# A change to a kernel

A Trainium2 kernel in Tile. Each change is traced through the code before it is run; then its result is given, and at the end why.

## The inputs

From the reference program:

~~~python
D_MODEL = 1024
BATCH = 1
SEQ = 512
DEPTH = 2
GRID_W = 64
ROPE_THETA = 10000.0
EPS = 1e-6
Q_BLOCK = 128
MLA_HEADS = 8
MLA_Q_LORA = 256
MLA_KV_LORA = 128
MLA_NOPE = 64
MLA_ROPE = 32
MLA_V = 64
MLA_QK = MLA_NOPE + MLA_ROPE
GQA_HEADS = 8
GQA_KV_HEADS = 2
GQA_HEAD_DIM = 64
POOL_WINDOWS = (2, 4, 8, 16)
POOL_GROUPS = 4
POOL_GROUP = 128
POOL_WIDTH = POOL_GROUPS * POOL_GROUP
N_BRANCH = 3
MLA_OUT = MLA_HEADS * MLA_V
GQA_OUT = GQA_HEADS * GQA_HEAD_DIM
D_FF = 2816
CONV_W = 3
IN_SIZES = (MLA_Q_LORA, MLA_KV_LORA, MLA_ROPE,
            GQA_HEADS * GQA_HEAD_DIM, GQA_KV_HEADS * GQA_HEAD_DIM, GQA_KV_HEADS * GQA_HEAD_DIM,
            POOL_WIDTH, N_BRANCH * D_MODEL)
IN_WIDTH = (MLA_Q_LORA + MLA_KV_LORA + MLA_ROPE
            + (GQA_HEADS + 2 * GQA_KV_HEADS) * GQA_HEAD_DIM
            + POOL_WIDTH + N_BRANCH * D_MODEL)
kernel_name = 'hybrid_mla_gqa_pool_convffn_encoder'
_drawn_inputs = setup_inputs
def setup_inputs(seed: int = 0) -> dict:
    key = jax.random.key(seed)
    ks = jax.random.split(key, 24)
    f32 = jnp.float32
    def dense(k, shape, fan_in):
        return jax.random.normal(k, shape, f32) * (fan_in ** -0.5)
    def gain(k, shape):
        return 1.0 + 0.1 * jax.random.normal(k, shape, f32)
    L = DEPTH
    conv_center = jnp.zeros((CONV_W, 1), f32).at[CONV_W // 2].set(1.0)
    return {
        'x': jax.random.normal(ks[0], (BATCH, SEQ, D_MODEL), f32),
        'attn_norm_g': gain(ks[1], (L, D_MODEL)),
        'w_in': dense(ks[2], (L, D_MODEL, IN_WIDTH), D_MODEL),
        'mla_q_norm_g': gain(ks[3], (L, MLA_Q_LORA)),
        'mla_w_uq': dense(ks[4], (L, MLA_Q_LORA, MLA_HEADS * MLA_QK), MLA_Q_LORA),
        'mla_kv_norm_g': gain(ks[5], (L, MLA_KV_LORA)),
        'mla_w_ukv': dense(ks[6], (L, MLA_KV_LORA, MLA_HEADS * (MLA_NOPE + MLA_V)), MLA_KV_LORA),
        'mla_q_head_g': gain(ks[7], (L, MLA_QK)),
        'mla_k_head_g': gain(ks[8], (L, MLA_QK)),
        'gqa_q_head_g': gain(ks[9], (L, GQA_HEAD_DIM)),
        'gqa_k_head_g': gain(ks[10], (L, GQA_HEAD_DIM)),
        'pool_w': dense(ks[11], (L, POOL_GROUPS, POOL_GROUP, POOL_GROUP), POOL_GROUP),
        'pool_scale': gain(ks[12], (L, POOL_WIDTH)),
        'w_branch_mla': dense(ks[13], (L, MLA_OUT, D_MODEL), MLA_OUT),
        'w_branch_gqa': dense(ks[14], (L, GQA_OUT, D_MODEL), GQA_OUT),
        'w_branch_pool': dense(ks[15], (L, POOL_WIDTH, D_MODEL), POOL_WIDTH),
        'w_out': dense(ks[16], (L, D_MODEL, D_MODEL), D_MODEL),
        'ffn_norm_g': gain(ks[17], (L, D_MODEL)),
        'ffn_w_up': dense(ks[18], (L, D_MODEL, 2 * D_FF), D_MODEL),
        'ffn_conv_w': conv_center[None] + 0.3 * jax.random.normal(ks[19], (L, CONV_W, 2 * D_FF), f32),
        'ffn_conv_b': 0.01 * jax.random.normal(ks[20], (L, 2 * D_FF), f32),
        'ffn_w_down': dense(ks[21], (L, D_FF, D_MODEL), D_FF),
    }
def setup_inputs(seed=0):
    import zlib
    import numpy as np
    out = dict(_drawn_inputs(seed))
    spreads = {}
    factors = {'mla_q_norm_g': 7.654,
     'mla_kv_norm_g': 4.207,
     'mla_q_head_g': 6.963,
     'mla_k_head_g': 6.554,
     'gqa_q_head_g': 8.0,
     'gqa_k_head_g': 8.0,
     'ffn_conv_b': 5.543}
    for name, (base, spread) in spreads.items():
        noise = np.random.default_rng([zlib.crc32(name.encode()), seed]).standard_normal(out[name].shape)
        drawn = base * np.exp(spread * noise) if base else spread * noise
        out[name] = __import__('jax').numpy.asarray(drawn.astype(out[name].dtype))
    for name, factor in factors.items():
        out[name] = (out[name] * factor).astype(out[name].dtype)
    return out
~~~

## The kernel

This version passes the check below. Parts that the changes do not touch are left out, as marked.

~~~python
import heapq
from contextlib import ExitStack
import numpy as np
import concourse.bass as bass
import concourse.tile as tile
from concourse import mybir
from concourse._compat import with_exitstack
F32 = mybir.dt.float32
F32R = mybir.dt.float32r
I32 = mybir.dt.int32
AF = mybir.ActivationFunctionType
ALU = mybir.AluOpType
AX = mybir.AxisListType
PSUM = bass.MemoryType.PSUM
P = 128
T = 512
D = 1024
KC = D // P
# ... lines 19 to 30 left out
SOONER = {1: 3 * KC, 0: 6 * KC}
# ... lines 32 to 35 left out
LA = 3
END = object()
OUT_ORDER = [(0, 0), (1, 0), (0, 1), (1, 1)] + [(m, h) for m in range(2, KC) for h in range(2)]
RSQRT_BITS = 1597463007.0
# ... lines 40 to 46 stand in the diff
C_BIAS = 0.2
PRM_AG, PRM_FG, PRM_PS, PRM_CQ, PRM_CKV = 0, 8, 16, 20, 22
PRM_W0 = 23
PRM_W1 = PRM_W0 + 2 * FC
PRM_W2 = PRM_W1 + 2 * FC
# ... lines 52 to 56 left out
def _order(br):
    r, lag = [], LAG[br]
    for m in range(KC + lag):
        r += [(k, pos.index(m)) for k, b, pos in EXTRA if b == br and m in pos]
        if m < KC:
# ... lines 62 to 66 left out
UNITS = {"g": KC, "b": 4, "q": 4, "n": 2, "v": 2}
def _widths():
    r = [384] * KC + [T] * 8 + [T] * KC + [288] * 4 + [T] + [288] * 4
    for br in (2, 1, 0):
        late = []
        for k, _ in _order(br):
# ... lines 73 to 100 left out
        for _ in self.gen:
            raise AssertionError("more units than said")
class Clock:
    SEM = 0.15
    def __init__(self):
        self.now, self.n, self.heap, self.busy = 0.0, 0, [], False
        self.fin, self.free, self.ready = 0.0, {}, {}
        self.source = self.last = None
    def at(self, dt, fn):
        heapq.heappush(self.heap, (self.now + dt, self.n, fn))
        self.n += 1
    def took(self, engine, cost):
        start = self.now + (0.0 if self.source is None else 0.13 if self.source == engine else self.SEM)
        self.free[engine] = max(start, self.free.get(engine, 0.0)) + cost
        self.last = engine
        self.fin = max(self.fin, self.free[engine])
    def pop(self):
        t, _, fn = heapq.heappop(self.heap)
        keep, self.now = self.now, t
        busy, self.busy = self.busy, True
        self.fin = t
        fn()
        self.busy = busy
        self.now = keep
    def to(self, t):
# ... lines 126 to 129 left out
        self.now = max(t, self.now)
# ... lines 131 to 139 left out
    def chain(self, *steps, after=0.2):
        def go(n, source=None):
            if n == len(steps):
                return
            keys, fn = steps[n] if isinstance(steps[n], tuple) else ((), steps[n])
            late = [self.ready.get(k, self.now + 0.5) for k in keys]
            if late and max(late) > self.now:
                self.at(max(late) - self.now, lambda: go(n))
                return
            self.fin, self.source, self.last = self.now, source, None
            fn()
            source, self.source = self.last, None
            self.at(max(0.0, self.fin - self.now), lambda: go(n + 1, source))
        self.at(after, lambda: go(0))
# ... lines 154 to 156 left out
class Engine:
    TABLE = {AF.Exp: 2, AF.Tanh: 2, AF.Silu: 3}
    def __init__(self, ck, eng, kind):
        self.ck, self.eng, self.kind, self.table = ck, eng, kind, 0
# ... lines 161 to 165 left out
    def activation(self, out, in_, func, **k):
        t = self.TABLE.get(func)
        if t and t != self.table and not (t == 2 and func is AF.Tanh and self.table == 3):
            self.table = t
            self.ck.took(self.kind, 1.28)
        self._count(out, 0.00084, 0.09 + 0.09 * (len(k) > 0))
        return self.eng.activation(out, in_, func, **k)
    def _two(self, out, *a):
        self._count(out, *((0.14, 0.1) if ALU.pow in a else (0.002145, 0.127) if self.kind == "Pool" else (0.00105, 0.07)))
    def tensor_tensor(self, out, *a):
        self._two(out, *a)
        return self.eng.tensor_tensor(out, *a)
    def scalar_tensor_tensor(self, out, *a):
        self._two(out)
        return self.eng.scalar_tensor_tensor(out, *a)
# ... lines 181 to 192 left out
    def transpose(self, out, in_):
        self._two(out)
        return self.eng.transpose(out, in_)
    def memset(self, out, v):
# ... lines 197 to 203 stand in the diff
    at, need, done, chain = ck.at, ck.need, ck.done, ck.chain
    V, A, G = Engine(ck, nc.vector, "DVE"), Engine(ck, nc.scalar, "ACT"), Engine(ck, nc.gpsimd, "Pool")
    PE, SY = nc.tensor, nc.sync
    cp = ctx.enter_context(tc.tile_pool(name="cp", bufs=1))
    rawp = ctx.enter_context(tc.tile_pool(name="rawp", bufs=RAW))
    hlp = ctx.enter_context(tc.tile_pool(name="hlp", bufs=LA + 3))
    sp = ctx.enter_context(tc.tile_pool(name="sp", bufs=NSLOT))
    wp = ctx.enter_context(tc.tile_pool(name="wp", bufs=NWIDE))
    sm = ctx.enter_context(tc.tile_pool(name="sm", bufs=2))
    pp = ctx.enter_context(tc.tile_pool(name="pp", bufs=1, space=PSUM))
    dp = ctx.enter_context(tc.tile_pool(name="dp", bufs=1, space=bass.MemoryType.DRAM))
    uid = [0]
    def slot(name, dt=F32):
        uid[0] += 1
        t = sp.tile([P, SLOT], dt, tag="s", name=f"{name}_{uid[0]}")
        return t
    def wide(name):
        uid[0] += 1
        return wp.tile([P, WIDE], F32, tag="w", name=f"{name}_{uid[0]}")
    def small(name, shape, dt=F32, bufs=2):
        uid[0] += 1
        t = sm.tile(shape, dt, tag=name, name=f"{name}_{uid[0]}", bufs=bufs)
        return t
    nbank = {"acc": 2, "S": 1, "ST": 2, "AV": 2, "mi": 1}
    banks = {k: [0.0] * n for k, n in nbank.items()}
    def ps(tag):
        while not banks[tag]:
            ck.pop()
        ck.to(heapq.heappop(banks[tag]))
        uid[0] += 1
        t = pp.tile([P, T], F32, tag=tag, name=f"ps_{tag}_{uid[0]}", bufs=nbank[tag])
        return t
# ... lines 236 to 240 left out
    def free(tag):
        heapq.heappush(banks[tag], ck.fin + ck.SEM)
    def f(ap):
        return ap.bitcast(F32)
# ... lines 245 to 250 left out
        t = slot("raw") if i < KC else rawp.tile([P, 1024], F32, tag="raw", name=f"raw{i}")
# ... lines 252 to 254 left out
    def w_split():
# ... lines 256 to 261 left out
        lo = hlp.tile([P, T], F32R, tag="wl", name=f"wl{j}")
        ck.fin = ck.now
# ... lines 264 to 268 left out
        ck.free[e.kind] = max(ck.free.get(e.kind, 0.0), ck.fin + ck.SEM)
# ... lines 270 to 275 left out
    def pick(bias, t=0.0):
# ... lines 277 to 291 left out
    def mm(o, lhsT, rhs, start, stop):
        PE.matmul(o, lhsT=lhsT, rhs=rhs, start=start, stop=stop)
        ck.to(ck.now + max(0.107, rhs.shape[-1] / 2370.0))
    def turn(o, src):
        PE.transpose(o, src, ident)
        ck.to(ck.now + 0.107)
    def mm3(o, lh, ll, rh, rl, start, stop):
        mm(o, lh, rh, start, False)
        mm(o, lh, rl, False, False)
        mm(o, ll, rh, False, stop)
    XM = cp.tile([P, KC, T], F32, tag="XM", name="XM")
    HH = cp.tile([P, KC, T], F32R, tag="HH", name="HH")
    HL = cp.tile([P, KC, T], F32R, tag="HL", name="HL")
    unit = cp.tile([P, P], F32R, tag="unit", name="unit")
    C = cp.tile([P, NCST], F32, tag="C", name="C")
    xsp = dp.tile([KC, P, T], F32, tag="xsp", name="xsp")
# ... lines 308 to 314 stand in the diff
        t = cp.tile([P, NPRM], F32, tag=f"prm{l}", name=f"prm{l}")
        prms.append(t)
    def split(hi, lo, src, scale=None, eng=None):
        steps = []
        if scale is None:
            steps.append(lambda: A.activation(hi, src, AF.Copy))
            steps.append(lambda: (eng or V).tensor_tensor(lo, src, f(hi), ALU.subtract))
        else:
            steps.append(lambda: A.activation(hi, src, AF.Copy, scale=scale))
            steps.append(lambda: V.scalar_tensor_tensor(lo, src, scale, f(hi), ALU.mult, ALU.subtract))
        return steps
    def norm_steps(gen, kc, g, sq):
        xk = XM[:, kc, :]
        hh, hl = HH[:, kc, :], HL[:, kc, :]
        t = sq if kc == 0 or sq is None else slot("sqt")
        def hi():
            A.activation(hh, xk, AF.Copy, scale=g)
            if sq is not None:
                A.activation(t[:, :T], xk, AF.Square)
        def lo():
            V.scalar_tensor_tensor(hl, xk, g, f(hh), ALU.mult, ALU.subtract)
            done("H", gen, kc)
        def add():
            if kc > 0:
                G.tensor_tensor(sq[:, :T], sq[:, :T], t[:, :T], ALU.add)
            done("sq", gen, kc)
        return [hi, lo, add]
# ... lines 342 to 371 left out
    def norm_finish(gen, out, force=False):
        if gen not in parts or not (force or ck.ready.get(("prt", gen), 1e9) + D_SUM <= ck.now):
            return
        need(("prt", gen))
        s2 = ps("S")
        mm(s2[:, :16], C[:, C_GRP:C_GRP + P], parts.pop(gen), True, True)
        a, a4 = small("fac", [P, 16]), small("fac4", [P, 16])
        rt, rbc = out["rt"], out["rbc"] = small("rt", [P, 4]), slot("rbc")
        def mean():
            V.tensor_scalar(a, s2[:, :16], 1.0 / D, EPS, ALU.mult, ALU.add)
            free("S")
        def tokens():
            V.tensor_tensor(a4, a, C[:, C_SEL:C_SEL + 16], ALU.mult)
            V.tensor_reduce(rt, a4.rearrange("p (b g) -> p b g", g=4), AX.X, ALU.add)
            done("rt", gen)
        def rows():
            V.transpose(rbc[:, :T].rearrange("p (j r) -> p j r", r=32), bc(a.unsqueeze(2), [P, 16, 32]))
            done("rbc", gen)
        chain(mean, lambda: G.tensor_tensor(a, a, bc(mhalf, [P, 16]), ALU.pow), tokens, rows, after=0.3)
# ... lines 391 to 401 left out
    def bc(ap, shape):
        return ap.to_broadcast(shape)
    def rope_steps(dst, src, cs, sn, shape, half, eng2, eng=None):
        hold = []
        def parts():
# ... lines 407 to 416 left out
            if dst is not src:
                eng2.tensor_tensor(dst, src, cs, ALU.mult)
        def add():
            if dst is src:
# ... lines 421 to 423 left out
    def layer(l, sq, xsrc):
        pr = prms[l]
        G1, G2 = 2 * l, 2 * l + 1
        def col(i):
            return pr[:, i:i + 1]
        gt = slot("gb")
        at(0.5 if l else 8.0, lambda: SY.dma_start(gt[:, :512], gb[l].partition_broadcast(P)))
        tabs = [slot("tabg"), slot("tabg")]
# ... lines 432 to 437 stand in the diff
            V.tensor_scalar(gt[:, 256:384], gt[:, 256:384], 96.0 ** -0.5, None, ALU.mult)
            for tb, o in zip(tabs, (0, 128)):
                for i, c0 in ((0, C_CG), (1, C_SG)):
                    G.tensor_tensor(
                        tb[:, 256 * i:256 * i + 256].rearrange("p (b f) -> p b f", b=4),
                        C[:, c0:c0 + 256].rearrange("p (b f) -> p b f", b=4),
                        bc(gt[:, None, o + 64 * i:o + 64 * i + 64], [P, 4, 64]), ALU.mult)
            for n, (o, c0) in enumerate(((256 + 64, C_CM), (352, C_SM), (384 + 64, C_CM), (480, C_SM))):
                G.tensor_tensor(
                    tabm[:, 128 * n:128 * n + 128].rearrange("p (b f) -> p b f", b=4),
                    C[:, c0:c0 + 128].rearrange("p (b f) -> p b f", b=4),
                    bc(gt[:, None, o:o + 32], [P, 4, 32]), ALU.mult)
        if l:
            at(8.0, tables)
        else:
            chain(([("rt", G1)], tables), after=20.0)
        def tok_major(banks, wd, between=None):
            for kc in range(KC):
# ... lines 456 to 458 left out
                need(("H", G1, kc))
                if st["use"] == 1:
                    for n, (x_, w_) in enumerate(((HH, wh), (HL, wh), (HH, wl))):
                        for b in range(4):
                            mm(banks[b][:, :wd], x_[:, kc, b * P:b * P + P], w_[:, :wd], n == 0, False)
# ... lines 464 to 480 left out
        nrm = {}
# ... lines 482 to 489 left out
        ssr = small("ssr", [P, 40])
# ... lines 491 to 509 left out
        def pool_steps(g, acc, tag):
# ... lines 511 to 521 left out
            def window(step):
# ... lines 523 to 526 left out
                (G if g >= 2 else V).tensor_tensor(nx[:, c0:c1], wins[-1][:, i0[0]:i0[1]], wins[-1][:, i1[0]:i1[1]],
                                                   ALU.add)
                wins.append(nx)
            def mix():
# ... lines 531 to 533 left out
                V.scalar_tensor_tensor(cur[:, 8:520], cur[:, 8:520], 1.0 / WINDOWS[g], p[:, 8:520],
                                       ALU.mult, ALU.subtract)
# ... lines 536 to 539 left out
                chain(*tail, after=ck.fin - ck.now)
            st_ = [([("rbc", G1)], evac)]
            step = 2
            while step <= WINDOWS[g]:
                st_.append(lambda step=step: window(step))
                step *= 2
            return st_ + [mix]
        ptags = ("AV", "AV", "mi", "S")
# ... lines 548 to 554 stand in the diff
            d = dp.tile([4, P, 384], F32, tag=f"dl{l}", name=f"dl{l}")
            trs, tos = [], []
            def turn_block(b):
                trs.append(slot("tr"))
                V.transpose(trs[b][:, :384], mx[b][:, :384])
            def put(b):
                SY.dma_start(d[b], trs[b][:, :384])
                ck.fin = ck.now + (D_OUT if b == 3 else 0.1)
            def get(j):
                to = slot("tf")
                src = d.rearrange("b (i f) (c t) -> c f (b i) t", i=4, t=32)
                for c in range(4):
                    SY.dma_start(to[32 * c:32 * c + 32, :T].rearrange("f (g t) -> f g t", t=32), src[4 * j + c])
                chain(*split(lat[j][0][:, :T], lat[j][1][:, :T], to[:, :T], col(PRM_CQ + j)),
                      lambda: done("latT", l, j), after=D_LAT)
                ck.fin = ck.now + 1.5
# ... lines 571 to 573 left out
            chain(*steps, *[lambda j=j: get(j) for j in (2, 0, 1)], after=0.1)
        chain(([("lat", l, 0)], lat_turn))
        qtags = ("AV", "AV", "mi", "ST")
        gqb = [ps(t) for t in qtags]
        VG, KAB = [], []
        vg0 = small("vg0", [P, 4, 2])
        for b in range(4):
            v = slot("vg", F32R)
            VG.append((v[:, 0:256].rearrange("p (h f) -> p h f", f=P), vg0[:, b]))
        for j in range(2):
            KAB.append((slot("ka", F32R), slot("kb", F32R)))
# ... lines 585 to 592 stand in the diff
        def gq_square(b):
            j = slot("gqs")
            A.activation(j[:, :T], gqb[b], AF.Square, scale=rtok(b))
            def sums():
                V.tensor_reduce(ssr[:, 8 * b:8 * b + 8], j[:, :T].rearrange("p (h f) -> p h f", f=64),
                                AX.X, ALU.add)
                done("gqs", l, b)
            chain(([("rop", l, min(b + 1, 3))], sums), after=ck.fin - ck.now + 0.1)
        def gq_rope(b):
            q, o = (t.rearrange("p (h f) -> p h f", f=64) for t in (gqb[b], gqo[b][:, :T]))
            cs = bc(tabs[0][:, None, 64 * b:64 * b + 64], [P, 8, 64])
            sn = bc(tabs[0][:, None, 256 + 64 * b:320 + 64 * b], [P, 8, 64])
            parts, add = rope_steps(o, q, cs, sn, [P, 8, 64], 32, V, G)
            parts()
            free(qtags[b])
# ... lines 608 to 614 stand in the diff
        def gq_norm(b):
            o = gqo[b][:, :T].rearrange("p (h f) -> p h f", f=64)
            G.tensor_tensor(o, o, bc(ssr[:, 8 * b:8 * b + 8].unsqueeze(2), [P, 8, 64]), ALU.mult)
            done("gqn", l, b)
        chain(*[lambda b=b: gq_square(b) for b in range(4)])
        chain(*[lambda b=b: gq_rope(b) for b in range(4)])
        chain(([("gqs", l, b) for b in range(4)], gq_mean), *rsqrt_steps(ssr[:, 0:32], 32, ("ssr", l)), gq_token,
              *[([("gqr", l, b), ("gkn", l)], lambda b=b: gq_norm(b)) for b in range(4)])
        opool = {}
        def pool_product():
            wh, wl = wnext()
            for g, tag in enumerate(qtags):
                need(("mix", l, g))
                acc = ps(tag)
# ... lines 629 to 632 left out
                chain(*split(oh[:, :T], ol[:, :T], acc, col(PRM_PS + g)),
                      lambda g=g, tag=tag: (free(tag), done("op", l, g)))
        ktags = ("acc", "acc", "S", "ST")
        kvb = [ps(t) for t in ktags]
        tok_major(kvb, 288, pool_product)
        gkn, kj, gk1 = slot("gkn"), slot("kj"), slot("gk1")
        krt = small("krt", [P, 4, 32], bufs=1)
# ... lines 640 to 656 left out
        def kv_evac(b):
# ... lines 658 to 661 left out
            def lo():
# ... lines 663 to 670 left out
        def gk_turn():
            kT = ps("S")
            for b in range(4):
                turn(kT[:, b * P:b * P + P], gk1[:, b * P:b * P + P])
            def hi():
                for j in range(2):
                    ka, kb = KAB[j]
# ... lines 678 to 680 left out
            def lo():
                for j in range(2):
                    ka, kb = KAB[j]
# ... lines 684 to 689 left out
        def gates(br, okey, odst, mode):
# ... lines 691 to 700 left out
            def branch(m):
# ... lines 702 to 717 left out
                def fin():
# ... lines 719 to 724 left out
                else:
                    mh, ml = slot("mgh", F32R), slot("mgl", F32R)
                    merged[m] = (mh, ml)
                    chain(product, add, *split(mh[:, :T], ml[:, :T], XM[:, m, :]), fin)
            extra, tick, when = None, 0, None
            for k, m in _order(br):
# ... lines 731 to 735 left out
                while more:
                    n = tick - first
                    if extra and (tick % 2 == 0 if when == "q" else k == "g" and n in ((2, 6) if when == "n" else (3,))):
                        if next(extra, END) is END:
# ... lines 740 to 742 left out
                    more = next(work, END) is not END
                    yield
        mla_make = {}
        VM = {}
# ... lines 747 to 753 stand in the diff
        def make_q(g):
            ws = (wnext(), wnext())
            for b in range(4):
                if b:
                    yield
                bs = slice(b * P, b * P + P)
                acc = ps("acc")
# ... lines 761 to 765 left out
            if g == 1:
                chain(([("ssq", l, i, b) for i in range(2) for b in range(4)],
                       lambda: G.tensor_scalar(ss[:, 0], ss[:, 0], 1.0 / 96, EPS, ALU.mult, ALU.add)),
                      *rsqrt_steps(ss[:, 0].rearrange("p g b c -> p (g b c)"), 32, ("ssmq", l), G),
                      *[z for i in range(2) for z in q_norm(i)])
        def q_out(g, b, acc):
            j = slot("mqs")
            def copies():
                copy(MQ[g][:, b].rearrange("p h f -> p (h f)"), acc[:, :384])
                free("acc")
            def sums():
                V.tensor_reduce(ss[:, 0, g, b], j[:, :384].rearrange("p (h f) -> p h f", f=96), AX.X, ALU.add)
                done("ssq", l, g, b)
            chain(copies, lambda: A.activation(j[:, :384], MQ[g][:, b].rearrange("p h f -> p (h f)"), AF.Square), sums)
        def q_norm(g):
# ... lines 781 to 784 left out
            def scale(p):
# ... lines 786 to 793 left out
        def make_n(g):
# ... lines 795 to 812 left out
            def sums():
# ... lines 814 to 823 left out
        def n_out(g, p, acc):
# ... lines 825 to 829 left out
            def sums():
# ... lines 831 to 844 left out
        def make_v(g):
# ... lines 846 to 848 left out
            for p in range(2):
                if p:
                    yield
                acc = ps("acc")
                two_blocks(acc, lh, ll, wh, wl, p)
                v_out(g, p, acc)
        def v_out(g, p, acc):
            vs = []
            for i in range(2):
# ... lines 858 to 860 left out
                G.memset(f(vh[:, :, 64:65]), 1.0)
# ... lines 862 to 864 left out
            def hi():
                for vh, _, src in vs:
                    copy(vh[:, :, 0:64], src)
            def lo():
                for vh, v0, src in vs:
                    V.tensor_tensor(vh[:, :, 65:P], src[:, :, 1:64], f(vh[:, :, 1:64]), ALU.subtract)
                for vh, v0, src in vs:
                    V.tensor_tensor(v0, src[:, :, 0], f(vh[:, :, 0]), ALU.subtract)
                free("acc")
                done("vm", l, 2 * p, g)
                done("vm", l, 2 * p + 1, g)
# ... lines 876 to 882 stand in the diff
            o = tr[:, :P * n].rearrange("p (j b t) -> p b j t", j=n, b=4)
            def turn_blocks():
                for b0, nb, src in srcs:
                    V.transpose(o[:, b0:b0 + nb], src.rearrange("p b (j f) -> p b j f", f=32))
            def put():
                SY.dma_start(d, tr[:, :P * n])
                ck.fin = ck.now + D_OUT
            def get():
# ... lines 891 to 907 stand in the diff
                if gqa:
                    return t_pair(h) if h % 2 == 0 else None
                s = hs.setdefault(h, {})
                need(("tq", l, h))
# ... lines 912 to 921 stand in the diff
                    tp = turned.pop(("tp", h))[:, :T]
                else:
                    tp = ps("mi")
                    for b in range(4):
                        need(("gqn", l, b))
                        turn(tp[:, b * P:b * P + P], gqo[b][:, :P])
                need(("kab", l))
                steps = []
                for i in range(2):
                    s = hs[h + i] = {}
# ... lines 932 to 937 stand in the diff
                        (G if h else V).tensor_tensor(qa[other, :T], tp[own], f(qa[own, :T]), ALU.subtract)
                        if i == 1 and h == 0:
                            free("mi")
                        A.activation(qb[0:64, :T], qa[own, :T], AF.Copy)
                        done(*key("q", h + i))
                    steps.append((hi, lo))
                chain(steps[0][0], steps[1][0], steps[0][1], steps[1][1])
            def go_turn(h):
                if not gqa:
                    mla_turn("tq", h)
                    mla_turn("tk", h)
                elif h in (2, 4, 6):
                    chain(([("gqn", l, b) for b in range(4)], lambda: None),
                          *block_turn("tp", h, [(b, 1, gqo[b][:, None, 64 * h:64 * h + P]) for b in range(4)], 4),
                          after=0.0)
            def t_k(h):
                if gqa:
                    return
                s = hs.setdefault(h, {})
                need(("tk", l, h))
# ... lines 958 to 968 stand in the diff
                s = hs[h]
                need(key("q", h))
# ... lines 971 to 987 stand in the diff
                if not gqa:
                    need(key("kl", h))
                tag = soonest("ST", "mi")
                sc = ps(tag)
# ... lines 992 to 1002 stand in the diff
                    A.activation(sc, sc, AF.Exp)
                def hi():
                    copy(ph[:, :T], sc)
                    done(*key("ph", h, k))
                def lo():
                    V.tensor_tensor(pl[:, :T], sc, f(ph[:, :T]), ALU.subtract)
                    done(*key("pl", h, k))
                def rest():
                    if k == 0:
                        s["t"] = slot("vt", F32R)
                        A.activation(s["t"][:, :T], sc, AF.Copy, scale=vals(h, k)[1])
                    else:
                        t = s["t"][:, :T]
                        V.scalar_tensor_tensor(t, sc, vals(h, k)[1], f(t),
                                               ALU.mult, ALU.add)
                    free(tag)
                    if k == 3:
                        done(*key("t", h))
                chain(ex, hi, lo, ([("vg", l, k) if gqa else ("vm", l, k, h // 4)], rest))
            def vals(h, k):
                if gqa:
# ... lines 1024 to 1029 left out
            def av_hi(h, k):
                s = hs[h]
                need(key("ph", h, k))
                if k == 0:
                    s["av"] = ps("AV")
                mm(s["av"], vals(h, k)[0], s["p", k][0][:, :T], k == 0, False)
            def av_lo(h, k):
                s = hs[h]
                need(key("pl", h, k))
                mm(s["av"], vals(h, k)[0], s.pop(("p", k))[1][:, :T], False, False)
            def av_rest(h):
                s = hs[h]
                need(key("t", h))
                mm(s["av"], unit, s["t"][:, :T], False, True)
                o_out(h)
            def o_out(h):
# ... lines 1046 to 1048 left out
                raw, sums = ot
                js = slice(64 * (h % 2), 64 * (h % 2) + 64)
                def in_order(o, src):
                    if not gqa or h > 1:
                        o = o.rearrange("p (b i t) -> p i b t", b=4, i=4)
                        src = src.rearrange("p (i b t) -> p i b t", b=4, i=4)
                    A.activation(o, src, AF.Copy)
                def copies():
                    in_order(sums[js, :T], s["av"][64:128])
                    in_order(raw[js, :T], s["av"][0:64])
# ... lines 1059 to 1065 stand in the diff
                    G.tensor_tensor(raw[:, :T], raw[:, :T], sums[:, :T], ALU.add)
                steps = [copies]
                if h % 2 == 1:
                    oh, ol = slot("oh", F32R), slot("ol", F32R)
                    odst[h // 2] = (oh, ol)
                    turned, inv = slot("otr"), small("oinv", [P, 16])
                    steps += [lambda: V.transpose(turned[:, :T], sums[:, :T]),
                              lambda: V.reciprocal(inv, turned[:, :T].rearrange("p (b f) -> p b f", f=32)[:, :, 0])]
                    steps += [add, lambda: (A.activation(inv[32:64], inv[0:32], AF.Copy),
                                            A.activation(inv[96:128], inv[64:96], AF.Copy))]
                    steps += [lambda: V.transpose(sums[:, :T].rearrange("p (b f) -> p b f", f=32),
                                                  bc(inv.unsqueeze(2), [P, 16, 32]))]
                    steps += [lambda: (V if h == 7 else G).tensor_tensor(raw[:, :T], raw[:, :T], sums[:, :T], ALU.mult),
                              *split(oh[:, :T], ol[:, :T], raw[:, :T], eng=V if h == 7 else G),
# ... lines 1080 to 1082 left out
            tt, tq, tk, s0, ds, ah, al, end = PLAN[kind]
            for h in range(8):
                p0 = 4.0 * (h - 1)
                plan += [(p0 + tq, t_q, (h,)), (p0 + tk, t_k, (h,))]
                if h > gqa:
# ... lines 1088 to 1126 left out
        rest = {br: Filler(gates(br, *a), units(br)) for br, a in ((1, ("og", ogqa, "add")), (0, ("om", omla, "last")))}
# ... lines 1128 to 1156 left out
        sq = slot("sq")
# ... lines 1158 to 1175 left out
        fin = {}
        def up_evac(c, part, acc, tag):
            ci = c + part * FC
            u, a = slot("u"), slot("a")
            def scale():
                V.tensor_tensor(u[:, :T], acc, fin["rbc"][:, :T], ALU.mult)
                free(tag)
            steps = [
                ([("rbc", G2)], scale),
                lambda: A.activation(a[:, :T], u[:, :T], AF.Identity, bias=col(PRM_B + ci),
                                     scale=col(PRM_W1 + ci)),
# ... lines 1187 to 1215 left out
        sq = None if last else slot("sq")
        idx, tail = 0, []
        two = [ps(t) for t in ("mi", "S")] if last else None
# ... lines 1219 to 1225 left out
        for m in range(KC):
            tag = tags[m % 3]
            acc = ps(tag)
            for kc in range(FC):
# ... lines 1230 to 1234 left out
                if not (last and m == KC - 1):
# ... lines 1236 to 1248 left out
            def resid(m=m, acc=acc, tag=tag):
                V.tensor_tensor(XM[:, m, :], acc, XM[:, m, :], ALU.add)
                free(tag)
                SY.dma_start(out[m] if last else xsp[m], XM[:, m, :])
            steps = [resid]
            if not last:
                steps += norm_steps(G2 + 1, m, prms[l + 1][:, PRM_AG + m:PRM_AG + m + 1], sq)
            chain(*steps)
        return sq
    sq = slot("sq")
    nc.scalar.dma_start(prms[0][:, :PRM_W0], prm[0][:, :PRM_W0])
    warm = small("warm", [P, 1], bufs=1)
    ones = slot("ones", F32R)[:, :P]
# ... lines 1262 to 1272 stand in the diff
    for _ in range(8):
        PE.matmul(idle, lhsT=ones, rhs=ones[:, None, :].to_broadcast([P, 4, P]), start=True, stop=True)
    free("mi")
    for kc in range(KC):
        SY.dma_start(XM[:, kc, :], x[kc])
        w_dma()
    SY.dma_start(C, cst)
    SY.dma_start(prms[0][:, PRM_W0:], prm[0][:, PRM_W0:])
    for l in range(1, L):
# ... lines 1282 to 1299 stand in the diff
    ck.drain()
    assert st["use"] == len(pieces), st
def _blocks(wm, kcs):
    n = wm.shape[1]
# ... lines 1304 to 1306 left out
def _pack_weights(i):
    res = []
    for l in range(L):
        cq, ckv, kr, gq, gk, gv, pool, gate = np.split(
            i["w_in"][l], np.cumsum([256, 128, 32, 512, 128, 128, 512]), axis=1)
        def rows(*parts):
            wm = np.concatenate(parts, axis=1)
            return [wm[kc * P:kc * P + P] for kc in range(KC)]
        res += rows(cq, ckv)
        for g in range(4):
            res += _cut(_blocks(pool[:, g * P:g * P + P], KC))
# ... lines 1318 to 1348 left out
    for (sl, _, _), a in zip(pieces, res):
        slots[sl].append(a)
    return np.concatenate([np.concatenate(a, axis=1).reshape(-1) for a in slots])
def _pack_params(i):
# ... lines 1353 to 1357 left out
    prm = np.concatenate([cols(i["attn_norm_g"]), cols(i["ffn_norm_g"]), cols(i["pool_scale"]),
# ... lines 1359 to 1367 left out
def _tables(rot):
# ... lines 1369 to 1371 left out
    ang = np.concatenate([(t // GRID_W).astype(np.float32)[:, None] * inv,
                          (t % GRID_W).astype(np.float32)[:, None] * inv], axis=1).astype(np.float64)
    c, s = np.cos(ang), np.sin(ang)
    def tok(a):
        return a.astype(np.float32).reshape(4, P, rot).transpose(1, 0, 2).reshape(P, 4 * rot)
    return tok(np.concatenate([c, c], axis=1)), tok(np.concatenate([-s, s], axis=1))
def _constants():
    cg, sg = _tables(64)
    cm, sm = _tables(32)
    t = np.arange(T)
    edge = []
    for w in WINDOWS:
        cnt = np.clip(t + w - w // 2, 0, T) - np.clip(t - w // 2, 0, T)
        r = w / cnt
        edge += [r[:8], r[-8:]]
    edge = np.broadcast_to(np.concatenate(edge).astype(np.float32), (P, 64))
    p = np.arange(P)
    group = (p[:, None] % 32 == p[None, :] % 32).astype(np.float32)
    sel = (p[:, None] // 32 == np.arange(16)[None, :] % 4).astype(np.float32)
    return np.concatenate([np.eye(P, dtype=np.float32), cg, sg, cm, sm, edge, group, sel], axis=1)
def kernel(**inputs):
    import concourse.bacc as bacc
    from concourse.bass_utils import run_bass_kernel_spmd
    i = {k: np.asarray(v) for k, v in inputs.items()}
    prm, gbv = _pack_params(i)
    arrays = {
        "x": np.ascontiguousarray(i["x"][0].T).reshape(KC, P, T),
        "w": _pack_weights(i),
# ... lines 1400 to 1405 stand in the diff
           for n, a in arrays.items()}
    aps["out"] = nc.dram_tensor("out", (KC, P, T), F32, kind="ExternalOutput").ap()
    with tile.TileContext(nc) as tc:
        trunk(tc, **aps)
    r = run_bass_kernel_spmd(nc, [arrays], core_ids=[0])
    y = r.results[0]["out"]
    return np.ascontiguousarray(y.reshape(D, T).T)[None]
~~~

## The check

Each version is built for the chip and then run in the instruction-level simulator with its race detector on. The run must end, and the outputs must be finite and agree with the reference within bounds. A version can fail by a data race, a semaphore race, a deadlock, NaN or inf, wrong values, a read of memory that it has not written, or a refusal by the build. The simulator fills memory that was never written with NaN and refuses most reads of bytes that still belong to an earlier tile. Tile gives a tile its slot at its first write; tiles of one tag take their slots in the order in which the code first writes them, while other ready work may be reordered; a deadlock over slots is found when the kernel is built.

## Change 1, to the kernel above

~~~diff
--- before.py
+++ after.py
@@ -40,7 +40,7 @@
 SLACK = 35
 PLAN = {"gqa": (-4.2, -1.0, -0.2, 0.0, 0.65, 2.411, 4.57, 32.003),
         "mla": (-6.2, -2.9, -1.0, 0.1, 0.64, 1.678, 1.82, 35.5)}
-D_ROW, D_OUT, D_IN, D_LAT = 3.4, 3.2, 4.0, 6.0
+D_OUT, D_IN, D_LAT = 3.2, 4.0, 6.0
 D_FREE, D_SUM = 0.8, 2.0
 REST = 0.4
 W_BIAS = 2.54
@@ -197,7 +197,7 @@
         self._count(out, 0.0003, 0.06)
         return self.eng.memset(out, v)
 @with_exitstack
-def trunk(ctx: ExitStack, tc: tile.TileContext, x, w, prm, gb, cst, out):
+def trunk(ctx: ExitStack, tc: tile.TileContext, x, w, prm, gb, cst, pad, out):
     nc = tc.nc
     ctx.enter_context(tc.manual_schedule())
     ck = Clock()
@@ -308,7 +308,6 @@
     ident = C[:, C_ID:C_ID + P]
     mhalf = cp.tile([P, 1], F32, tag="mhalf", name="mhalf")
     eps = cp.tile([P, 1], F32, tag="eps", name="eps")
-    mask = cp.tile([P, 1], F32, tag="mask", name="mask")
     MQ, MK = [[cp.tile([P, 4, 4, 96], F32, tag=f"{n}{g}", name=f"{n}{g}") for g in range(2)] for n in ("MQ", "MK")]
     prms = []
     for l in range(L):
@@ -432,6 +431,7 @@
         tabm = slot("tabm")
         gcol = small("gcol", [P, 1], bufs=1)
         def tables():
+            V.memset(gcol, 1.0)
             V.tensor_tensor(gcol[0:96], pr[0:96, PRM_MQ:PRM_MQ + 1], pr[0:96, PRM_MQ + 1:PRM_MQ + 2], ALU.mult)
             V.tensor_scalar(gcol[0:64], gcol[0:64], 96.0 ** -0.5, None, ALU.mult)
             V.tensor_scalar(gt[:, 0:128], gt[:, 0:128], 64.0 ** -0.5, None, ALU.mult)
@@ -548,7 +548,7 @@
         for g in range(4):
             acc = ps(ptags[g])
             for n, _ in enumerate(feat_major(acc, G1)):
-                norm_finish(G1, nrm, g == 1 and n == 7)
+                norm_finish(G1, nrm, g == 2 and n == 4)
             chain(*pool_steps(g, acc, ptags[g]))
         lat = [(slot("cth", F32R), slot("ctl", F32R)) for _ in range(3)]
         def lat_turn():
@@ -585,8 +585,11 @@
         def set_ones():
             for vh, _ in VG:
                 V.memset(f(vh[:, :, 64:65]), 1.0)
+        def set_keys():
             for _, kb in KAB:
-                V.memset(f(kb[64:65, :T]), 1.0)
+                G.memset(f(kb[64:P, :T]), 0.0)
+                G.memset(f(kb[64:65, :T]), 1.0)
+        at(0.5, set_keys)
         at(14.0, set_ones)
         tok_major(gqb, T)
         gqo = [slot("gqr") for _ in range(4)]
@@ -608,7 +611,7 @@
             done("rop", l, b)
             chain(add, lambda: done("gqr", l, b), after=ck.fin - ck.now)
         def gq_mean():
-            V.scalar_tensor_tensor(ssr[:, 0:32], ssr[:, 0:32], 1.0 / 64, bc(eps, [P, 32]), ALU.mult, ALU.add)
+            A.activation(ssr[:, 0:32], ssr[:, 0:32], AF.Identity, bias=eps, scale=1.0 / 64)
         def gq_token():
             s_ = ssr[:, 0:32].rearrange("p (b h) -> p b h", b=4)
             V.tensor_tensor(s_, s_, bc(nrm["rt"].unsqueeze(2), [P, 4, 8]), ALU.mult)
@@ -747,7 +750,7 @@
         vm0 = small("vm0", [P, 4, 8])
         ss = small("ssm", [P, 2, 2, 4, 4])
         krr = small("krr", [P, 4, 32], bufs=1)
-        kj_ = small("kj", [P, 4, 32], bufs=1)
+        kj_ = slot("kj2")[:, :P].rearrange("p (b f) -> p b f", b=4)
         kss = small("kss", [P, 4], bufs=1)
         def rotary():
             G.tensor_tensor(kj_, krt, krt, ALU.mult)
@@ -876,7 +879,7 @@
             chain(hi, lo)
         mla_make.update(q=make_q, n=make_n, v=make_v)
         turned = {}
-        def block_turn(what, h, srcs, n):
+        def block_turn(what, h, srcs, n, rest=None):
             tr, to = slot("tr"), slot("tf")
             turned[what, h] = to
             d = dp.tile([P, P * n], F32, tag=f"d{what}{l}{h}", name=f"d{what}{l}{h}")
@@ -891,17 +894,18 @@
                 for j in range(n):
                     SY.dma_start(to[32 * j:32 * j + 32, :T].rearrange("f (i c) -> f i c", i=4),
                                  d.rearrange("(i f) (j c) -> j f i c", i=4, j=n)[j])
+                if rest is not None:
+                    SY.dma_start(to[32 * n:P, :T], rest)
                 ck.fin = ck.now + D_IN
                 done(what, l, h)
             return turn_blocks, put, get
         def mla_turn(what, h):
-            m = (MQ if what == "tq" else MK)[h // 4]
+            m, rest = (MQ[h // 4], pad[0]) if what == "tq" else (MK[h // 4], pad[1])
             chain(([("mq" if what == "tq" else "mk", l, h // 4)], lambda: None),
-                  *block_turn(what, h, [(0, 4, m[:, :, h % 4, :])], 3), after=0.0)
+                  *block_turn(what, h, [(0, 4, m[:, :, h % 4, :])], 3, rest), after=0.0)
         def attention(kind, fill, okey, odst):
             gqa = kind == "gqa"
             hs, ot = {}, []
-            kd = P if gqa else 96
             def key(*k):
                 return (kind, l) + k
             def t_q(h):
@@ -912,10 +916,10 @@
                 qf = turned.pop(("tq", h))
                 qa, qb = s["qa"], s["qb"] = slot("qa", F32R), slot("qb", F32R)
                 def lo():
-                    G.tensor_tensor(qb[0:96, :T], qf[0:96, :T], f(qa[0:96, :T]), ALU.subtract)
+                    G.tensor_tensor(qb[:, :T], qf[:, :T], f(qa[:, :T]), ALU.subtract)
                     done(*key("q", h))
-                chain(lambda: A.activation(qf[0:96, :T], qf[0:96, :T], AF.Copy, scale=gcol[0:96]),
-                      lambda: A.activation(qa[0:96, :T], qf[0:96, :T], AF.Copy), lo, after=0.0)
+                chain(lambda: A.activation(qf[:, :T], qf[:, :T], AF.Copy, scale=gcol),
+                      lambda: A.activation(qa[:, :T], qf[:, :T], AF.Copy), lo, after=0.0)
             def t_pair(h):
                 if h:
                     need(("tp", l, h))
@@ -932,6 +936,7 @@
                     s["ka"], s["kb"] = KAB[h // 4]
                     qa, qb = s["qa"], s["qb"] = slot("qa", F32R), slot("qb", F32R)
                     own, other = slice(64 * i, 64 * i + 64), slice(64 - 64 * i, P - 64 * i)
+                    G.memset(f(qb[64:P, :T]), 0.0)
                     def hi(qa=qa, own=own):
                         A.activation(qa[own, :T], tp[own], AF.Copy)
                     def lo(i=i, qa=qa, qb=qb, own=own, other=other):
@@ -958,11 +963,10 @@
                 kf = turned.pop(("tk", h))
                 ka, kb = s["ka"], s["kb"] = slot("kh", F32R), slot("kl", F32R)
                 def hi():
-                    G.memset(f(ka[96:97, :T]), 1.0)
-                    A.activation(ka[0:96, :T], kf[0:96, :T], AF.Copy)
+                    A.activation(ka[:, :T], kf[:, :T], AF.Copy)
                     done(*key("kh", h))
                 def lo():
-                    G.tensor_tensor(kb[0:96, :T], kf[0:96, :T], f(ka[0:96, :T]), ALU.subtract)
+                    G.tensor_tensor(kb[:, :T], kf[:, :T], f(ka[:, :T]), ALU.subtract)
                     done(*key("kl", h))
                 chain(hi, lo, after=0.0)
             def s_max(h, b):
@@ -971,17 +975,25 @@
                 if not gqa:
                     need(key("kh", h))
                 if b == 0:
-                    s["nm"] = small("nm", [P, 4], F32R)
+                    s["nm"] = small("nm", [P, 4])
                 sc = ps("S")
-                mm(sc, s["qa"][0:kd, b:T:4], s["ka"][0:kd, :T], True, True)
+                mm(sc, s["qa"][:, b * P:b * P + P], s["ka"][:, :T], True, True)
                 def red():
                     V.tensor_reduce(s["nm"][:, b:b + 1], sc, AX.X, ALU.max, negate=True)
                     free("S")
+                nmt = small("nmt", [P, P], bufs=1) if b == 3 else None
+                def lie():
+                    V.transpose(nmt.rearrange("p (b t) -> p b t", t=32), bc(s["nm"].unsqueeze(2), [P, 4, 32]))
                 def row():
-                    nc.scalar.dma_start(f((s["qb"][64:65] if gqa else s["qa"][96:97])[:, :T]), f(s["nm"]))
-                    ck.fin = ck.now + D_ROW
+                    o = (s["qb"][64:96] if gqa else s["qa"][96:P])[:, :T].rearrange("p (b g t) -> p b g t", b=4, t=32)
+                    for g in range(4):
+                        n = nmt[32 * g:32 * g + 32].rearrange("p (b t) -> p b t", t=32)
+                        if g < 2:
+                            A.activation(o[:, :, g], n, AF.Copy)
+                        else:
+                            G.tensor_tensor(o[:, :, g], n, bc(f(unit[32 * g:32 * g + 32, 0:1].unsqueeze(2)), [32, 4, 32]), ALU.mult)
                     done(*key("m", h))
-                chain(red, *[row] * (b == 3))
+                chain(red, *[lie, row] * (b == 3))
             def probs(h, k):
                 s = hs[h]
                 need(key("m", h), key("q", h))
@@ -992,11 +1004,11 @@
                 kb_ = slice(k * P, k * P + P)
                 if gqa:
                     mm(sc, s["ka"][:, kb_], s["qa"][:, :T], True, False)
-                    mm(sc, s["kb"][0:65, kb_], s["qb"][0:65, :T], False, True)
+                    mm(sc, s["kb"][:, kb_], s["qb"][:, :T], False, True)
                 else:
-                    mm(sc, s["kb"][0:96, kb_], s["qa"][0:96, :T], True, False)
-                    mm(sc, s["ka"][0:96, kb_], s["qb"][0:96, :T], False, False)
-                    mm(sc, s["ka"][0:97, kb_], s["qa"][0:97, :T], False, True)
+                    mm(sc, s["kb"][:, kb_], s["qa"][:, :T], True, False)
+                    mm(sc, s["ka"][:, kb_], s["qb"][:, :T], False, False)
+                    mm(sc, s["ka"][:, kb_], s["qa"][:, :T], False, True)
                 ph, pl = slot("ph", F32R), slot("pl", F32R)
                 s["p", k] = (ph, pl)
                 def ex():
@@ -1059,7 +1071,7 @@
                     free("AV")
                 def add():
                     if h == 7:
-                        V.scalar_tensor_tensor(raw[:, :T], sums[:, :T], mask, raw[:, :T], ALU.mult, ALU.add)
+                        V.scalar_tensor_tensor(raw[:, :T], sums[:, :T], warm, raw[:, :T], ALU.mult, ALU.add)
                         return
                     for j in (0, 64):
                         G.memset(sums[j:j + 1, :T], 0.0)
@@ -1262,11 +1274,11 @@
     V.memset(f(ones), 1.0)
     V.memset(warm, 0.0)
     A.activation(warm, warm, AF.Exp)
+    V.memset(warm, 1.0)
+    for j in (0, 64):
+        V.memset(warm[j:j + 1], 0.0)
     V.memset(mhalf, -0.5)
     V.memset(eps, EPS)
-    V.memset(mask, 1.0)
-    for j in (0, 64):
-        V.memset(mask[j:j + 1], 0.0)
     G.memset(f(unit), 0.0)
     G.memset(f(unit[:, 0:1]), 1.0)
     idle = ps("mi")
@@ -1282,18 +1294,20 @@
         SY.dma_start(prms[l], prm[l])
     for j in range(KC):
         at(3.7 + 1.85 * (j > 0) + 1.5 * max(0, j - 1), lambda j=j: w_ahead(j))
-    def square(kc, t):
-        A.activation(t[:, :T], XM[:, kc, :], AF.Square)
+    sqt, btags = {}, ("AV", "AV", "mi", "S")
+    def square(kc):
+        sqt[kc] = ps(btags[kc % 4]) if kc else sq[:, :T]
+        A.activation(sqt[kc], XM[:, kc, :], AF.Square)
         done("sqt", kc)
-    def sum_up(kc, t):
+    def sum_up(kc):
         if kc > 0:
-            V.tensor_tensor(sq[:, :T], sq[:, :T], t[:, :T], ALU.add)
+            V.tensor_tensor(sq[:, :T], sq[:, :T], sqt[kc], ALU.add)
+            free(btags[kc % 4])
         done("sq", 0, kc)
-    sqt = [sq] + [slot("sqt") for _ in range(1, KC)]
     for kc in range(KC):
         chain(*norm_steps(0, kc, prms[0][:, PRM_AG + kc:PRM_AG + kc + 1], None)[:2], after=3.4 + 1.27 * kc)
-        at(9.0 + 1.27 * kc, lambda kc=kc: square(kc, sqt[kc]))
-    chain(*[([("sqt", kc)], lambda kc=kc: sum_up(kc, sqt[kc])) for kc in range(KC)], after=11.0)
+        at(9.0 + 1.27 * kc, lambda kc=kc: square(kc))
+    chain(*[([("sqt", kc)], lambda kc=kc: sum_up(kc)) for kc in range(KC)], after=11.0)
     ck.to(4.3)
     for l in range(L):
         sq = layer(l, sq, x if l == 0 else xsp)
@@ -1400,6 +1414,7 @@
         "prm": prm,
         "gb": gbv,
         "cst": np.ascontiguousarray(_constants()),
+        "pad": np.stack([np.zeros((32, T), np.float32), np.eye(32, 1, dtype=np.float32) * np.ones(T, np.float32)]),
     }
     nc = bacc.Bacc("TRN2", target_bir_lowering=False, num_devices=1, dynamic_dma_scratch_size=1024)
     aps = {n: nc.dram_tensor(n, a.shape, mybir.dt.from_np(a.dtype), kind="ExternalInput").ap()
~~~

### Trace

1. Hunks in order.
 - `D_ROW` dropped; `trunk` takes `pad`; tile `mask` dropped.
 - `tables`: `V.memset(gcol, 1.0)` over [P,1].
 - Forced `norm_finish` moves from g=1, n=7 to g=2, n=4 (bank tag `S`).
 - `set_keys` at 0.5: Pool memsets `kb[64:P]` to 0 and `kb[64:65]` to 1.
 - `gq_mean` moves from DVE to ACT.
 - `kj_`: from `sm` to an `sp` slot.
 - `block_turn`/`mla_turn`: extra DMA of `pad` into `to[96:128]`; `kd` dropped.
 - `t_q`, `t_k`: 128 rows. `t_pair`: memset of `qb[64:P]`.
 - `s_max`: contiguous query blocks, `nmt` [P,P] with bufs=1, row built by ACT and Pool instead of a DMA.
 - `probs`: all matmuls with K=128.
 - `add` at h=7 uses `warm`; `warm` is rewritten at setup.
 - Layer-0 squares go to PSUM tags AV, AV, mi, S. `pad` array added.

2. `D_ROW` and `kd`: the printed uses, `ck.fin = ck.now + D_ROW` and the `s_max` slice, are both replaced. `mask`: its printed use becomes `warm`. Left-out lines could name them, but no printed line does.

3. `pad`: `np.eye(32, 1)` is (32,1), times ones(512) gives (32,512); the stack is (2,32,512) fp32. `aps` is built from `arrays`, so `trunk(tc, **aps)` receives it by name. `pad[0]` is 32x512 and `to[32 * n:P, :T]` with n=3 is rows 96..127, also 32x512. For "tp", n=4 and `rest` is None, so no empty DMA. The inner `def rest()` in `probs` and `rest = {br: ...}` in `layer` are other scopes.

4. `gcol`: is row 96..127 written before `scale=gcol` reads it? `V.memset(gcol, 1.0)` covers all 128, then rows 0..95 are overwritten in order with tracked writes. Closed.

5. MLA operand rows. `qf[96:128]` = 0, times 1.0 = 0; `qa[96:128]` = 0; `qb[96:128]` = 0-0. `kf` row 96 is 1 and 97..127 are 0; `ka` copies it (1.0 survives rounding), `kb` there is 0. In `s_max`, rows 96..127 add 0*1 and 0*0, so the maximum is unchanged. In `probs`, with `qa[96:128]` = -max: kb·qa adds 0, ka·qb adds 1*0, ka·qa adds 1*(-max) from row 96 and 0 from the rest. That is exactly one subtraction.
 Could `lo`, which now reads `qa[:, :T]` including row 96, see -max? `done(*key("q", h))` sits in `lo`, and `s_max` has `need(key("q", h))` before its first matmul; `row` follows b=3. So `lo` is issued before `row`, and the overwrite is a tracked write after read. Closed.

6. GQA operand rows. `qb[64:P]` is zeroed in `t_pair`, then `row` fills `qb[64:96]` with -max in all 32 rows; 96..127 stay 0. `kb` row 64 = 1, 65..127 = 0. The K=128 product adds one -max. Rows 0..63 of `qb` are written by `A.activation(qb[0:64, :T], ...)`. Rows 0..63 of `kb` are written in left-out lines that also fed the old `kb[0:65]` read. So no row is unwritten. The two `kb` memsets overlap on partition 64, which one Pool core serves in both, and the write pair is tracked. Old `kb` memsets removed from `set_ones` are replaced at an earlier time, well before `need(("kab", l))`.

7. Ordering of the maxima. Now sc partition p of block b is query 128b+p, so `nm[p,b]` belongs to column 128b+p. `V.transpose` takes 32x32 blocks (the Trainium skill's Vector page says block-only): input column 32b+i is `nm[p,b]`, so nmt[32g+i, 32b+t] = nm[32g+t, b]. The output view `p (b g t)` places that at 128b+32g+t. First: b=0,g=0,t=0 gives query 0. Middle: b=2,g=1,t=5 gives nm[37,2], column 293 = 256+37. Last: b=3,g=3,t=31 gives nm[127,3], column 511. All match. The old form, `b:T:4` with a DMA of [128,4], gave 4p+b; both halves were changed together. GQA heads above 1 have permuted columns, but the same columns feed `probs`.

8. Operand legality in `row`. ACT: 32 partitions from 0 or 32 to 64 or 96, all quadrant starts. Pool for g=2,3: both inputs start at 32g, all in SBUF, output at 64 or 96. The unit operand is `unit[...,0:1]`, set by `G.memset(f(unit[:, 0:1]), 1.0)` in all partitions, so it multiplies by 1. Its broadcast [32,1,1] to [32,4,32] agrees with `n`. Is rounding of -max into F32R harmful? The same value is subtracted from every key of one query, and the sums come from the same exponentials, so it cancels in the quotient.

9. `nmt` with bufs=1: can DVE block on its slot in a cycle? The tile of head h is released by its four `row` readers, on ACT and Pool, which depend on `lie` of head h. `row` is the next chain step after `lie`, and heads lie about 4 apart in the plan, so the next `lie` is issued after `row`. No cycle appears. Space: `nmt` 512 B replaces the `kj` tile's 512 B in `sm`; `mask` is gone.

10. `kj_` in a slot: [:, :P] reshaped to [P,4,32], same shape as before. It adds one live slot, and `kb` is first written about 13 earlier. On the other side, seven `sqt` slots of layer 0 disappear. NSLOT is left out, so the slot headroom cannot be formed; no printed line shows a cycle.

11. `gq_mean`: Identity with bias `eps` [P,1], written at setup, scale 1/64: x/64 + 1e-6, as before. SBUF in place on ACT is legal.

12. `warm`: 0, then Exp, then 1.0, then rows 0 and 64 to 0. The DVE write after the ACT write is tracked. The tile is tag `warm`, bufs=1, with no second printed tile, so it survives until h=7. Its values equal the old `mask`.

13. Squares in PSUM. kc=1 AV, 2 mi, 3 S, 4 AV, 5 AV, 6 mi, 7 S. `sum_up` reads `sqt[kc]` only after key ("sqt", kc), set after the dictionary entry. DVE has one PSUM input (the skill's PSUM page allows at most one), ACT writes fp32. The banks are freed after each add.
 Could the pool products hold both AV banks before square 5 asks for one, with the release hanging on the norm itself? Squares fall at 9.0+1.27kc, the last at 17.9. The first product is 8 trips of 12 matmuls of 384 columns, 12*0.162 = 1.94 each, so from 4.3 it ends near 19.8. The squares have taken their banks by then. Tags of that first product are left out; the total of 8 banks with pool on AV, AV, mi, S leaves acc and ST for it.

14. `norm_finish` at g=2, n=4: g=0,1 hold AV, AV and g=2 holds mi; `S` is taken by the norm and freed in `mean`, and in this loop only g=3 asks for `S` afterwards. Evacuations of g=0,1 wait on `("rbc", G1)`, but nothing before g=3 needs their banks. No circular wait.

15. Weighing: the -max row path is the riskiest new access, and it closes on the `p (b g t)` view paired with `b * P:b * P + P`, together with zeroed rows on both operands. The remaining risk is slot pressure from earlier `kb` and the extra `kj2`. The forecast is a pass.

Verdict before the run: it passes the check (chance of passing: 83 in 100).

### Result

The version passed the check. It also gave the right result on a Trainium2 chip.

## Why change 1 passed

A near version was refused by the build:

~~~text
AssertionError: tensor_tensor on nc.gpsimd: max with in0 dt.float32, in1 dt.float32 and out dt.float32r has no Pool-engine datapath: with a floating-point out the Pool engine runs only pow, or add, subtract and mult on floating-point inputs (neuron-cc: NCC_IBIR766 "the Pool engine only supports pow/add/subtract/mult for float TensorTensor", or NCC_IXCG966 / NCC_IXCG083 when in0 is a 32- or 64-bit integer); use nc.vector.tensor_tensor
  line 152, in <lambda>: self.at(max(0.0, self.fin - self.now), lambda: go(n + 1, source))
  line 150, in go: fn()
  line 994, in row: G.tensor_tensor(o[:, :, g], n, n, ALU.max)
  line 177, in tensor_tensor: return self.eng.tensor_tensor(out, *a)
~~~

From that version to this one:

~~~diff
--- before.py
+++ after.py
@@ -42,5 +42,5 @@
         "mla": (-6.2, -2.9, -1.0, 0.1, 0.64, 1.678, 1.82, 35.5)}
 D_OUT, D_IN, D_LAT = 3.2, 4.0, 6.0
-D_FREE, D_SUM = 0.8, 4.0
+D_FREE, D_SUM = 0.8, 2.0
 REST = 0.4
 W_BIAS = 2.54
@@ -992,5 +992,5 @@
                             A.activation(o[:, :, g], n, AF.Copy)
                         else:
-                            G.tensor_tensor(o[:, :, g], n, n, ALU.max)
+                            G.tensor_tensor(o[:, :, g], n, bc(f(unit[32 * g:32 * g + 32, 0:1].unsqueeze(2)), [32, 4, 32]), ALU.mult)
                     done(*key("m", h))
                 chain(red, *[lie, row] * (b == 3))
@@ -1295,16 +1295,18 @@
     for j in range(KC):
         at(3.7 + 1.85 * (j > 0) + 1.5 * max(0, j - 1), lambda j=j: w_ahead(j))
-    def square(kc, t):
-        A.activation(t[:, :T], XM[:, kc, :], AF.Square)
+    sqt, btags = {}, ("AV", "AV", "mi", "S")
+    def square(kc):
+        sqt[kc] = ps(btags[kc % 4]) if kc else sq[:, :T]
+        A.activation(sqt[kc], XM[:, kc, :], AF.Square)
         done("sqt", kc)
-    def sum_up(kc, t):
+    def sum_up(kc):
         if kc > 0:
-            V.tensor_tensor(sq[:, :T], sq[:, :T], t[:, :T], ALU.add)
+            V.tensor_tensor(sq[:, :T], sq[:, :T], sqt[kc], ALU.add)
+            free(btags[kc % 4])
         done("sq", 0, kc)
-    sqt = [sq] + [slot("sqt") for _ in range(1, KC)]
     for kc in range(KC):
         chain(*norm_steps(0, kc, prms[0][:, PRM_AG + kc:PRM_AG + kc + 1], None)[:2], after=3.4 + 1.27 * kc)
-        at(9.0 + 1.27 * kc, lambda kc=kc: square(kc, sqt[kc]))
-    chain(*[([("sqt", kc)], lambda kc=kc: sum_up(kc, sqt[kc])) for kc in range(KC)], after=11.0)
+        at(9.0 + 1.27 * kc, lambda kc=kc: square(kc))
+    chain(*[([("sqt", kc)], lambda kc=kc: sum_up(kc)) for kc in range(KC)], after=11.0)
     ck.to(4.3)
     for l in range(L):
~~~

The place where this could most easily have broken is the row of negated maxima in `row`. For `g` of 2 and 3 the copy from `nmt` runs on Pool and writes a float32r tile. The version keeps it legal with `G.tensor_tensor(o[:, :, g], n, bc(f(unit[32 * g:32 * g + 32, 0:1].unsqueeze(2)), [32, 4, 32]), ALU.mult)`. `G.memset(f(unit[:, 0:1]), 1.0)` makes the second operand 1 in every partition, so the product is `n`.

The near version had `G.tensor_tensor(o[:, :, g], n, n, ALU.max)` there, and the message quotes that line. The rule comes from the message: with a floating-point output, Pool's tensor_tensor runs only pow, or add, subtract and mult on floating-point inputs. The Trainium skill pages give no such list.

The values are right because the block transpose leaves query 128b+32g+t at `nmt[32g+i, 32b+t]`, and the view `p (b g t)` matches the slice `b * P:b * P + P`. On the key side only row 64 (GQA) or row 96 (MLA) is 1 and the rest of the padding is 0, so the maximum is subtracted once.

The trace in hindsight. The forecast was right. Step 8 decided the point behind the near refusal, but only in part: it checked partitions, memory and the value 1, and never asked whether Pool runs the ALU operation on floats. Steps 5 to 7 closed the values correctly. Step 6 (rows 0 to 63 of `kb`), step 10 (slot headroom) and step 13 (bank tags of the first product) rested on left-out lines. The simulator pass settles those doubts for this build; the chip run gave the right result too.

To carry over. When a copy is moved to Pool as a tensor_tensor with a floating-point output, check the ALU operation as well as the operands: the message allows only pow, add, subtract and mult, so multiplying by one builds where max of a tile with itself does not.
